# A change to a kernel

A Trainium2 kernel in Tile. Each change is traced through the code before it is run; then its result is given, and at the end why.

## The inputs

From the reference program:

~~~python
D_MODEL = 1024
BATCH = 1
SEQ = 512
DEPTH = 1
DEC_BATCH = 1
DEC_SEQ = 1024
PAST_LEN = 128
PLE_DIM = 256
SSD_WIDTH = 1024
SSD_HEAD_DIM = 64
SSD_HEADS = SSD_WIDTH // SSD_HEAD_DIM
SSD_GROUPS = 2
SSD_STATE = 128
SSD_CONV = 5
SSD_CHUNK = 128
XBC_WIDTH = SSD_WIDTH + 2 * SSD_GROUPS * SSD_STATE
HY_WIDTH = 1024
HY_GROUPS = 16
HY_SHORT = 3
HY_EMB = 33
HY_FILTER_HIDDEN = 64
HY_FAST_DECAY = 0.3
HY_SLOW_DECAY = 1.5
HY_DECAY_TARGET = 1e-2
MIX_WIDTH = SSD_WIDTH + HY_WIDTH
IN_COLS = SSD_WIDTH + XBC_WIDTH + 2 * SSD_HEADS + 3 * HY_WIDTH
FFN_HIDDEN = -(-8 * D_MODEL // (3 * 256)) * 256
EPS = 1e-6
kernel_name = "hymba_ssd_hyena_bidir_encoder"
~~~

The reference program's inputs, by name, type and shape:

~~~text
x_prompt: float32 [1, 512, 1024]
x_sample: float32 [1, 1024, 1024]
p_prompt: float32 [1, 1, 512, 256]
p_sample: float32 [1, 1, 1024, 256]
norm_mix_pre: float32 [1, 1024]
w_in: float32 [1, 1024, 5664]
ssd_conv_w: float32 [1, 5, 1536]
ssd_conv_b: float32 [1, 1536]
ssd_dt_bias: float32 [1, 2, 16]
ssd_a_log: float32 [1, 2, 16]
ssd_d: float32 [1, 16]
ssd_norm_w: float32 [1, 1024]
hy_conv_w: float32 [1, 3, 3072]
hy_conv_b: float32 [1, 3072]
hy_f_w1: float32 [1, 33, 64]
hy_f_b1: float32 [1, 64]
hy_f_w2: float32 [1, 64, 64]
hy_f_b2: float32 [1, 64]
hy_f_w3: float32 [1, 64, 64]
hy_f_b3: float32 [1, 64]
hy_f_w4: float32 [1, 64, 2048]
hy_f_freq: float32 [1, 64]
hy_bias: float32 [1, 1024]
hy_norm_w: float32 [1, 1024]
w_out: float32 [1, 2048, 1024]
norm_mix_post: float32 [1, 1024]
norm_ffn_pre: float32 [1, 1024]
w_gate: float32 [1, 1024, 2816]
w_up: float32 [1, 1024, 2816]
w_down: float32 [1, 2816, 1024]
norm_ffn_post: float32 [1, 1024]
ple_norm_pre: float32 [1, 1024]
w_ple_gate: float32 [1, 1024, 1024]
w_ple_proj: float32 [1, 256, 1024]
ple_norm_post: float32 [1, 1024]
~~~

## The kernel

This version passes the check below. Parts that the changes do not touch are left out, as marked.

~~~python
import functools
import math
from contextlib import ExitStack
import numpy as np
import concourse.bass as bass
import concourse.tile as tile
from concourse import mybir
from concourse.masks import make_identity
F32 = mybir.dt.float32
F32R = mybir.dt.float32r
BF16 = mybir.dt.bfloat16
AF = mybir.ActivationFunctionType
ALU = mybir.AluOpType
PSUM = bass.MemoryType.PSUM
D = 1024
LP, LS = 512, 1024
EPS = 1e-6
FFN = 2816
NF = FFN // 128
KAPPA = float(np.float32(math.sqrt(0.5)))
MAGIC = 12582912.0
TWO_PI = 2.0 * math.pi
# ... lines 23 to 25 left out
def shape_constants():
    out = {}
    for nm, L in (("p", LP), ("s", LS)):
        R = L // 128
# ... lines 30 to 34 left out
        cs = np.stack([np.cos(ang), np.sin(ang)], axis=2)
# ... lines 36 to 44 left out
        lo = math.log(1e-2) / 1.5
        hi = math.log(1e-2) / 0.3
# ... lines 47 to 54 left out
def urgent(f):
    @functools.wraps(f)
    def g(self, *a, **kw):
        with self.tc.high_priority():
            return f(self, *a, **kw)
    return g
class Seq:
    def __init__(self, nm, L, x, p, out):
        self.nm, self.L, self.x, self.p, self.out = nm, L, x, p, out
        self.R = L // 128
        self.nc = L // 128
        self.ng = L // 512
class Kern:
    def __init__(self, ctx, tc, ins, outs, cst):
        self.ctx, self.tc, self.nc, self.I, self.cst = ctx, tc, tc.nc, ins, cst
        self.P = Seq("p", LP, ins["x_prompt"][0], ins["p_prompt"][0, 0], outs[0][0])
        self.S = Seq("s", LS, ins["x_sample"][0], ins["p_sample"][0, 0], outs[1][0])
        self.n = 0
        for q in (self.P, self.S):
            d = lambda nm, shp: tc.dram_tile(shp, F32, name=f"{nm}_{q.nm}")
            L, R = q.L, q.R
# ... lines 76 to 87 left out
    def pool(self, name, bufs=1, side="left", **kw):
        return self.tc.tile_pool(name=name, bufs=bufs, side=side, **kw)
    def T(self, pool, shape, tag, dt=F32, bufs=None):
        self.n += 1
        if isinstance(pool, dict):
            pool, tag, bufs = pool[tag]
        kw = {} if bufs is None else {"bufs": bufs}
        return pool.tile(shape, dt, tag=tag, name=f"{tag}_{self.n}", **kw)
    def gps(self):
        return self.T(self.gpool, [128, 2, 512], "g")
    def stream(self, nm):
        self.apool, self.sp = self.pools[nm]
    def aps(self):
        return self.T(self.apool, [128, 512], "a")
    def setup(self):
        nc, I = self.nc, self.I
        cp = self.ctx.enter_context(self.pool("const"))
        self.wp = self.ctx.enter_context(self.pool("w", bufs=3))
        self.gpool = self.ctx.enter_context(self.pool("gps", bufs=2, space=PSUM))
        self.pools = {}
        for nm, n in (("m", 1), ("x", 3)):
            self.pools[nm] = (self.ctx.enter_context(self.pool("aps_" + nm, bufs=n, space=PSUM)),
                              self.ctx.enter_context(self.pool("small_" + nm, bufs=8)))
        self.stream("m")
        self.ident = self.T(cp, [128, 128], "ident")
        make_identity(nc, self.ident)
        self.nhalf = self.T(cp, [128, 32], "nhalf")
        nc.gpsimd.memset(self.nhalf, -0.5)
        self.tri = self.T(cp, [128, 3, 128], "tri")
        nc.sync.dma_start(self.tri, self.cst["tri"])
        def cols(tag, vecs):
            n = sum(v.shape[0] for v in vecs)
            st = self.T(cp, [128, 128], "cst_" + tag)
            nc.gpsimd.memset(st, 0.0)
            r = 0
            for v in vecs:
                k = v.shape[0]
                nc.scalar.dma_start(st[r:r + k, :], v)
                r += k
            ps = self.aps()
            nc.tensor.transpose(ps[:, 0:128], st, self.ident)
            t = self.T(cp, [128, 128], "cols_" + tag)
            nc.vector.tensor_copy(t, ps[:, 0:128])
            res, r = [], 0
            for v in vecs:
                k = v.shape[0]
                res.append(t[:, r:r + k])
                r += k
            assert n <= 128
            return res
        def ch(nm):
            return I[nm][0].rearrange("(k p) -> k p", p=128)
        (self.c_mixpre, self.c_ssdn, self.c_hyn, self.c_ffnpre, self.c_plepre, cw, cb) = cols(
            "a", [ch("norm_mix_pre"), ch("ssd_norm_w"), ch("hy_norm_w"), ch("norm_ffn_pre"),
                  ch("ple_norm_pre"), I["ssd_conv_w"][0].rearrange("w (k p) -> (w k) p", p=128),
                  ch("ssd_conv_b")])
        self.c_scw = cw.rearrange("p (w k) -> p w k", w=5)
        self.c_scb = cb
        hw, self.c_hcb = cols(
            "b", [I["hy_conv_w"][0].rearrange("w (k p) -> (w k) p", p=128), ch("hy_conv_b")])
        self.c_hcw = hw.rearrange("p (w k) -> p w k", w=3)
        def row(nm, src, n):
            t = self.T(cp, [128, n], nm)
            nc.scalar.dma_start(t, src.to_broadcast([128, n]))
            return t
        self.r_dtb = row("r_dtb", I["ssd_dt_bias"].rearrange("a d h -> a (d h)"), 32)
        alog = row("r_alog", I["ssd_a_log"].rearrange("a d h -> a (d h)"), 32)
        self.r_A = self.T(cp, [128, 32], "r_A")
        nc.scalar.activation(self.r_A, alog, AF.Exp)
        nc.vector.tensor_scalar(self.r_A, self.r_A, -1.0, None, ALU.mult)
        self.r_D = row("r_D", I["ssd_d"], 16)
        for q in (self.P, self.S):
            q.dt = self.T(cp, [128, q.nc, 32], "dt_" + q.nm)
    def load_w(self, src, a, b):
        nc = self.nc
        st = self.T(self.wp, [128, a, b], "wst")
        nc.sync.dma_start(st, src)
        hi = self.T(self.wp, [128, a, b], "whi", F32R)
        nc.scalar.activation(hi, st, AF.Copy)
        lo = self.T(self.wp, [128, a, b], "wlo", F32R)
        nc.gpsimd.tensor_tensor(out=lo, in0=st, in1=hi.bitcast(F32), op=ALU.subtract)
        return hi, lo
    def mm3(self, ps, l, r, first, last):
        nc = self.nc
        (lh, ll), (rh, rl) = l, r
        nc.tensor.matmul(ps, lh, rh, start=first, stop=False)
        nc.tensor.matmul(ps, lh, rl, start=False, stop=False)
        nc.tensor.matmul(ps, ll, rh, start=False, stop=last)
    def rstd(self, ss, n, w=1):
        nc = self.nc
        t = self.T(self.sp, [128, 16], "rs_t")
        nc.vector.tensor_scalar(t[:, :w], ss, 1.0 / n, EPS, ALU.mult, ALU.add)
        r = self.T(self.sp, [128, 16], "rs_r")
        nc.gpsimd.tensor_tensor(out=r[:, :w], in0=t[:, :w], in1=self.nhalf[:, :w], op=ALU.pow)
        return r[:, :w]
    def sumsq(self, pool, x):
        ss = self.T(self.sp, [128, 1], "ss")
        junk = self.T(pool, [128, x.shape[-1]], "junk", BF16, bufs=1)
        self.nc.scalar.activation(junk, x, AF.Square, accum_out=ss)
        return ss
    @urgent
    def norm_T(self, pool, xs, gain, uh, ul, off):
        nc = self.nc
        for x in xs:
            r = self.rstd(self.sumsq(pool, x), D)
            nc.vector.tensor_scalar(x, x, r, None, ALU.mult)
        for k in range(8):
            ps = self.aps()
            for j, x in enumerate(xs):
                nc.tensor.transpose(ps[:, j * 128:(j + 1) * 128], x[:, k * 128:(k + 1) * 128],
                                    self.ident)
            h = uh[:, k, off:off + 512]
            nc.scalar.activation(h, ps, AF.Copy, scale=gain[:, k:k + 1])
            nc.vector.scalar_tensor_tensor(ul[:, k, off:off + 512], ps, gain[:, k:k + 1],
                                           h.bitcast(F32), ALU.mult, ALU.subtract)
    @urgent
    def make_u(self, q, g, pool, upool):
        nc = self.nc
        uh = self.T(upool, [128, 8, 512], "uh", F32R)
        ul = self.T(upool, [128, 8, 512], "ul", F32R)
        xs = []
        for j in range(4):
            x = self.T(pool, [128, 1024], "tok" if j == 3 else "cv", bufs=2 if j == 3 else None)
            nc.sync.dma_start(x, q.x[g * 512 + j * 128:g * 512 + (j + 1) * 128, :])
            xs.append(x)
        self.norm_T(pool, xs, self.c_mixpre, uh, ul, 0)
        return uh, ul
    def win_T(self, q, u, c0, w=128):
        src = self.I["w_in"][0][:, c0:c0 + w].rearrange("(k p) m -> p k m", p=128)
        hi, lo = self.load_w(src, 8, w)
        ps = self.gps()
        for g in range(q.ng):
            uh, ul = u[g]
            for k in range(8):
                self.mm3(ps[:w, g, :], (hi[:, k, :], lo[:, k, :]), (uh[:, k], ul[:, k]),
                         k == 0, k == 7)
        return ps.rearrange("p a b -> p (a b)")[:w, :q.L]
    def conv(self, q, ps, out, wcol, bcol, width):
        nc = self.nc
        L, c = q.L, width // 2
        nc.scalar.activation(out, ps, AF.Identity, scale=wcol(c), bias=bcol)
        for w in range(width):
            d = w - c
            if d == 0:
                continue
            a, b = max(0, -d), L - max(0, d)
            nc.vector.scalar_tensor_tensor(out[:, a:b], ps[:, a + d:b + d], wcol(w), out[:, a:b],
                                           ALU.mult, ALU.add)
    def to_tokens(self, q, pool, srcs, dst, view):
        nc = self.nc
        n = len(srcs)
        t = self.T(pool, [128, n, 128], "tok", bufs=2)
        for i in range(0, n, 4):
            ps = self.aps()
            for j in range(4):
                nc.tensor.transpose(ps[:, j * 128:(j + 1) * 128], srcs[i + j], self.ident)
            nc.scalar.activation(t[:, i:i + 4, :], ps.rearrange("p (a b) -> p a b", a=4), AF.Copy)
        nc.scalar.dma_start(dst, t)
    def project(self, q, pool, u):
        nc, I = self.nc, self.I
        L = q.L
        def xbc(i):
            ps = self.win_T(q, u, 1024 + i * 128)
            c = self.T(pool, [128, L], "cv")
            self.conv(q, ps, c, lambda w: self.c_scw[:, w, i:i + 1], self.c_scb[:, i:i + 1], 5)
            nc.scalar.activation(c, c, AF.Silu)
            return c
        def chunks(c):
            return [c[:, j * 128:(j + 1) * 128] for j in range(q.nc)]
        for i in range(8, 12):
            c = xbc(i)
            if i < 10:
                nc.scalar.dma_start(q.bt[i - 8], c)
                self.to_tokens(q, pool, chunks(c), q.bk.rearrange("(c p) n -> p c n", p=128)[
                    :, :, (i - 8) * 128:(i - 7) * 128], None)
            else:
                nc.scalar.dma_start(q.ct[i - 10], c)
        ps = self.win_T(q, u, 2560, 32)
        dr = self.T(pool, [32, L], "tok", bufs=2)
        nc.scalar.activation(dr, ps, AF.Copy)
        ps = self.aps()
        for c in range(q.nc):
            nc.tensor.transpose(ps[:, c * 32:(c + 1) * 32], dr[:, c * 128:(c + 1) * 128], self.ident[0:32, 0:32])
        nc.vector.tensor_copy(q.dt, ps[:, :q.nc * 32].rearrange("p (c h) -> p c h", c=q.nc))
        for i in range(8):
            c = xbc(i)
            self.to_tokens(q, pool, chunks(c), q.xs.rearrange("(c p) n -> p c n", p=128)[
                :, :, i * 128:(i + 1) * 128], None)
        for i in range(4):
            ws = [self.load_w(I["w_in"][0][kh * 512:(kh + 1) * 512, i * 256:(i + 1) * 256].rearrange(
                "(k p) m -> p k m", p=128), 4, 256) for kh in range(2)]
            for b in range(q.nc // 4):
                pz = self.gps().rearrange("p a b -> p (a b)").rearrange("p (c n) -> p c n", c=4)
                for t in range(4):
                    s = slice(t * 128, (t + 1) * 128)
                    uh, ul = u[b]
                    for k in range(8):
                        hi, lo = ws[k // 4]
                        self.mm3(pz[:, t, :], (uh[:, k, s], ul[:, k, s]),
                                 (hi[:, k % 4, :], lo[:, k % 4, :]), k == 0, k == 7)
                zt = self.T(pool, [128, 4, 256], "tok", bufs=2)
                nc.scalar.activation(zt, pz, AF.Silu)
                nc.scalar.dma_start(q.z.rearrange("(c p) n -> p c n", p=128)[
                    :, b * 4:(b + 1) * 4, i * 256:(i + 1) * 256], zt)
    def project_hy(self, q, pool, u):
        nc = self.nc
        L, R = q.L, q.R
        for i in range(8):
            tl = []
            for part in (1, 2, 0):
                j = part * 8 + i
                ps = self.win_T(q, u, 2592 + j * 128)
                c = self.T(pool, [128, L], "cv")
                self.conv(q, ps, c, lambda w: self.c_hcw[:, w, j:j + 1], self.c_hcb[:, j:j + 1], 3)
                tl.append(c)
            x1, v, x0 = tl
            nc.gpsimd.tensor_tensor(out=x1, in0=x1, in1=v, op=ALU.mult)
            for src, dst in ((x1, q.g), (x0, q.x0)):
                sv = src.rearrange("p (m r) -> p r m", r=R)
                self.to_tokens(q, pool, [sv[:, r, :] for r in range(R)],
                               dst.rearrange("r m c -> m r c")[:, :, i * 128:(i + 1) * 128], None)
    def ssd(self, q):
        nc = self.nc
        C = q.nc
        with self.pool("ssdk_" + q.nm, side="right") as kp:
            with self.pool("ssdp_" + q.nm, side="right") as pp:
                prep = self.ssd_prep(q, kp, pp)
            with self.pool("ssd_" + q.nm, side="right") as sp:
                self.ssd_main(q, sp, *prep)
    def ssd_prep(self, q, kp, sp):
        nc = self.nc
        C = q.nc
        def dtile(tag, pool=None):
            return self.T(pool or sp, [128, C, 32], tag)
        def bc(r):
            return r.rearrange("p (o h) -> p o h", o=1).to_broadcast([128, C, 32])
# ... lines 324 to 369 left out
        nc.vector.tensor_tensor(out=dbf, in0=acs[:, :, 16:32], in1=acs[:, :, 0:16], op=ALU.subtract)
        nc.vector.tensor_scalar(nb, acs[:, :, 16:32], -1.0, None, ALU.mult)
        return dt, ea, et, wd, dbf, nb
    def ssd_main(self, q, sp, dt, ea, et, wd, dbf, nb):
        nc = self.nc
        C = q.nc
        if True:
            def hb(t):
                return t.rearrange("p (h o) -> p h o", o=1).to_broadcast([128, 8, 64])
            def h3(t):
                return t.rearrange("p (h e) -> p h e", h=8)
            def load(c, g, names):
                r = slice(c * 128, (c + 1) * 128)
                src = {"x": (q.xs[r, g * 512:(g + 1) * 512], 512), "z": (q.z[r, g * 512:(g + 1) * 512], 512),
                       "bk": (q.bk[r, g * 128:(g + 1) * 128], 128), "bt": (q.bt[g][:, r], 128),
                       "ct": (q.ct[g][:, r], 128)}
                res = []
                for nm in names:
                    s, w = src[nm]
                    t = self.T(sp, [128, w], "l" + nm, bufs=3 if nm in ("x", "ct", "bk") else 2)
                    nc.sync.dma_start(t, s)
                    res.append(t)
                return res
            def state(prev, nxt, x, bk, c, g, d):
                hs = slice(d * 16 + g * 8, d * 16 + g * 8 + 8)
                xw = self.T(sp, [128, 512], "xw", bufs=2)
                nc.gpsimd.tensor_tensor(out=h3(xw), in0=h3(x), in1=hb(wd[:, c, hs]), op=ALU.mult)
                ps = self.aps()
                nc.tensor.matmul(ps, bk, xw, start=True, stop=True)
                if prev is None:
                    nc.scalar.activation(nxt, ps, AF.Copy)
                else:
                    nc.vector.tensor_tensor(out=h3(nxt), in0=h3(prev), in1=hb(et[:, c, hs]), op=ALU.mult)
                    nc.vector.tensor_tensor(out=nxt, in0=nxt, in1=ps, op=ALU.add)
            def stage_a(c, g):
                rw = self.T(sp, [128, 2, 8, 128], "rw")
                for d in range(2):
                    nc.sync.dma_start(
                        rw[:, d], q.rows[d, c:c + 1, g * 8:(g + 1) * 8, :].to_broadcast([128, 8, 128]))
                xt, zt, bk, bt, ct = load(c, g, ("x", "z", "bk", "bt", "ct"))
                ps = self.aps()
                nc.tensor.matmul(ps[:, 0:128], bt, ct, start=True, stop=True)
                su, sl = self.T(sp, [128, 128], "su", bufs=2), self.T(sp, [128, 128], "sl", bufs=2)
                nc.vector.tensor_tensor(out=su, in0=ps[:, 0:128], in1=self.tri[:, 0, :], op=ALU.mult)
                nc.vector.tensor_tensor(out=sl, in0=ps[:, 0:128], in1=self.tri[:, 1, :], op=ALU.mult)
                E = self.T(sp, [128, 8, 128], "E", bufs=2)
                W = self.T(sp, [128, 8, 128], "W")
# ... lines 417 to 425 left out
                return xt, zt, bk, ct, E
            def stage_b(c, g, pb, pf, xt, zt, bk, ct, M):
                py = self.aps()
                for h in range(8):
                    nc.tensor.matmul(py[:, h * 64:(h + 1) * 64], M[:, h], xt[:, h * 64:(h + 1) * 64],
                                     start=True, stop=True)
                y = self.T(sp, [128, 512], "y", bufs=2)
                nc.gpsimd.tensor_tensor(out=h3(y), in0=h3(xt),
                                        in1=hb(self.r_D[:, g * 8:(g + 1) * 8]), op=ALU.mult)
                nc.vector.tensor_tensor(out=y, in0=y, in1=py, op=ALU.add)
                nf = None
                if c < C - 1:
                    nf = self.T(sp, [128, 512], "pf", bufs=2)
                    state(pf, nf, xt, bk, c, g, 0)
                for d, prev in ((0, pf), (1, pb[:, c, :] if c < C - 1 else None)):
                    if prev is None:
                        continue
                    po = self.aps()
                    nc.tensor.matmul(po, ct, prev, start=True, stop=True)
                    yo = self.T(sp, [128, 512], "yo")
                    hs = slice(d * 16 + g * 8, d * 16 + g * 8 + 8)
                    nc.vector.tensor_tensor(out=h3(yo), in0=h3(po), in1=hb(ea[:, c, hs]), op=ALU.mult)
                    nc.vector.tensor_tensor(out=y, in0=y, in1=yo, op=ALU.add)
                nc.vector.tensor_tensor(out=y, in0=y, in1=zt, op=ALU.mult)
                r = self.rstd(self.sumsq(sp, y), 512)
                nc.vector.tensor_scalar(y, y, r, None, ALU.mult)
                return nf, y
            def stage_c(c, g, y):
                pt = self.aps()
                mt = self.T(sp, [128, 4, 128], "mt", bufs=2)
                for j in range(4):
                    nc.tensor.transpose(pt[:, j * 128:(j + 1) * 128], y[:, j * 128:(j + 1) * 128], self.ident)
                for j in range(4):
                    k = g * 4 + j
                    nc.scalar.activation(mt[:, j], pt[:, j * 128:(j + 1) * 128], AF.Copy,
                                         scale=self.c_ssdn[:, k:k + 1])
                nc.scalar.dma_start(q.mix[g * 4:(g + 1) * 4, :, c * 128:(c + 1) * 128].rearrange(
                    "k p t -> p k t"), mt)
            units = [(c, g) for g in range(2) for c in range(C)]
            ready, done = {}, {}
            pb = pf = None
            for i in range(len(units) + 2):
                if i < len(units):
                    c, g = units[i]
                    ready[i] = stage_a(c, g)
                if 0 <= i - 1 < len(units):
                    c, g = units[i - 1]
                    if c == 0:
                        pf = None
                        pb = self.T(sp, [128, C, 512], "pb")
                        for cc in range(C - 1, 0, -1):
                            xt, bk = load(cc, g, ("x", "bk"))
                            state(None if cc == C - 1 else pb[:, cc, :], pb[:, cc - 1, :], xt, bk, cc, g, 1)
                    pf, done[i - 1] = stage_b(c, g, pb, pf, *ready.pop(i - 1))
                if 0 <= i - 2:
                    stage_c(*units[i - 2], done.pop(i - 2))
    def fwd(self, q, sp, fw, sig, out, need):
        nc = self.nc
        R = q.R
        V = nc.vector
        def tt(o, a, b, op):
            V.tensor_tensor(out=o, in0=a, in1=b, op=op)
        banks = {}
        def base(r0):
            ps = self.aps().rearrange("p (r c n) -> p r c n", r=2, c=2)
            for r in range(2):
                for c in range(2):
                    nc.tensor.matmul(ps[:, r, c], fw[:, r0 + r, c], sig[:, r0 + r], start=True, stop=True)
            return ps
        if R == 8:
            h4 = self.T(sp, [128, 4, 2, 128], "b4")
            for i in range(2):
                nc.scalar.activation(h4[:, 2 * i:2 * i + 2], base(4 + 2 * i), AF.Copy)
            sm = self.T(sp, [128, 2, 4, 2, 128], "b8", bufs=self.b8)
            for i in range(2):
# ... lines 501 to 504 left out
            X = sm[:, 0]
# ... lines 506 to 529 left out
            def comb(o, a, b, sgn):
                if ph == 0:
                    tt(o, a, b, ALU.add if sgn > 0 else ALU.subtract)
                else:
                    V.scalar_tensor_tensor(o, b, sgn * KAPPA, a, ALU.mult, ALU.add)
# ... lines 535 to 546 left out
    def inv(self, q, sp, Y):
        nc = self.nc
        R = q.R
        V = nc.vector
        def tt(o, a, b, op):
            V.tensor_tensor(out=o, in0=a, in1=b, op=op)
# ... lines 553 to 557 left out
        X = sm[:, 0]
        X8 = X.rearrange("p s c n -> p (s c) n")
        p0, p1, m0, n = (pm[:, 0, i] for i in range(4))
# ... lines 561 to 566 left out
        p0, p1, m0, n = (pm[:, 1, i] for i in range(4))
# ... lines 568 to 578 left out
        of = out.rearrange("p r c n -> p r (c n)")
# ... lines 580 to 585 left out
    def filt(self, q):
        nc, I = self.nc, self.I
        L, R = q.L, q.R
        with self.pool("filt_" + q.nm, bufs=1, side="right") as sp:
            with self.pool("filtm_" + q.nm, bufs=1, side="right") as mp:
                H, w4, br, fw = self.filt_mlp(q, sp, mp)
            with self.pool("filtw_" + q.nm, bufs=2, side="right") as wk:
                self.b8 = 2
                self.filt_spec(q, sp, wk, H, w4, br, fw)
    def filt_mlp(self, q, sp, mp):
        nc, I = self.nc, self.I
        L, R = q.L, q.R
        if True:
# ... lines 599 to 620 left out
            H = self.T(sp, [128, L], "H")
# ... lines 622 to 643 left out
    def filt_spec(self, q, sp, wk, H, w4, br, fw):
        nc = self.nc
        L, R = q.L, q.R
        if True:
            for b in range(8):
                cb = slice(b * 128, (b + 1) * 128)
                wn = self.T(sp, [128, R, 128], "wn", bufs=2)
                nc.sync.dma_start(wn, self.cst["win_" + q.nm][:, :, cb])
                Ks = self.T(sp, [128, R, 2, 128], "Ks")
                for i, need in enumerate(("cos", "sin")):
                    sg = self.T(sp, [128, R, 128], "sg")
                    for r0 in range(0, R, 4):
                        ps = self.aps().rearrange("p (r n) -> p r n", r=4)
                        for r in range(4):
                            rr = r0 + r
                            nc.tensor.matmul(ps[:, r], H[:, rr * 128:(rr + 1) * 128], w4[:, i, cb],
                                             start=True, stop=True)
                        nc.vector.tensor_tensor(out=sg[:, r0:r0 + 4], in0=ps, in1=wn[:, r0:r0 + 4], op=ALU.mult)
                    if i == 0:
                        nc.vector.tensor_tensor(out=sg[0:1, 0], in0=sg[0:1, 0], in1=br[:, cb], op=ALU.add)
                    self.fwd(q, wk, fw, sg, Ks, need)
                nc.gpsimd.dma_start(q.K[b], Ks.rearrange("p r c n -> p (r c n)"))
    def longconv(self, q):
        nc = self.nc
        L, R = q.L, q.R
        with self.pool("fft_" + q.nm, bufs=1, side="right") as base, \
                self.pool("fftw_" + q.nm, bufs=4, side="right") as sp:
            self.b8 = 4
            fw = self.T(base, [128, R, 2, 128], "fw")
            iv = self.T(base, [128, R, 2, 128], "iv")
            nc.sync.dma_start(fw, self.cst["fwd_" + q.nm])
            nc.sync.dma_start(iv, self.cst["inv_" + q.nm])
            def stage_f(b):
                gt = self.T(sp, [128, R, 128], "b4")
                nc.sync.dma_start(gt, q.g.rearrange("r m c -> m r c")[:, :, b * 128:(b + 1) * 128])
                return self.fwd(q, sp, fw, gt, None, "both")
            def stage_g(b, U):
                K = self.T(sp, [128, R, 2, 128], "K", bufs=1)
                nc.sync.dma_start(K.rearrange("p r c n -> p (r c n)"), q.K[b])
                V = self.T(sp, [128, R, 2, 128], "b8", bufs=self.b8)
                nc.gpsimd.tensor_tensor(out=V, in0=U, in1=K[:, :, ::-1], op=ALU.mult)
                nc.vector.tensor_tensor(out=K, in0=U, in1=K, op=ALU.mult)
                nc.vector.tensor_tensor(out=K[:, :, 0], in0=K[:, :, 0], in1=K[:, :, 1], op=ALU.subtract)
                nc.gpsimd.tensor_tensor(out=K[:, :, 1], in0=V[:, :, 0], in1=V[:, :, 1], op=ALU.add)
                X = self.inv(q, sp, K)
                x0 = self.T(sp, [128, R, 128], "b4")
                nc.sync.dma_start(x0, q.x0.rearrange("r m c -> m r c")[:, :, b * 128:(b + 1) * 128])
                for r0 in range(0, R, 4):
                    ps = self.aps().rearrange("p (r n) -> p r n", r=4)
                    for r in range(4):
                        for c in range(2):
                            nc.tensor.matmul(ps[:, r], iv[:, r0 + r, c], X[:, r0 + r, c],
                                             start=c == 0, stop=c == 1)
                    nc.vector.tensor_tensor(out=x0[:, r0:r0 + 4], in0=ps, in1=x0[:, r0:r0 + 4], op=ALU.mult)
                sq = self.T(sp, [128, R * 2, 64], "b4")
                y2 = x0.rearrange("p r (a e) -> p (r a) e", a=2)
                nc.scalar.activation(sq, y2, AF.Square)
                ss = self.T(self.sp, [128, 16], "hss")
                nc.vector.tensor_reduce(ss[:, :R * 2], sq, mybir.AxisListType.X, ALU.add)
                rs = self.rstd(ss[:, :R * 2], 64, R * 2)
                nc.vector.tensor_tensor(out=y2, in0=y2, in1=rs.rearrange("p (a o) -> p a o", o=1).to_broadcast(
                    [128, R * 2, 64]), op=ALU.mult)
                return x0
            def stage_h(b, y):
                mt = self.T(sp, [128, L], "b4")
                mv = mt.rearrange("p (m r) -> p r m", r=R)
                for r0 in range(0, R, 4):
                    ps = self.aps()
                    for r in range(4):
                        nc.tensor.transpose(ps[:, r * 128:(r + 1) * 128], y[:, r0 + r], self.ident)
                    nc.scalar.activation(mv[:, r0:r0 + 4], ps.rearrange("p (r n) -> p r n", r=4), AF.Copy,
                                         scale=self.c_hyn[:, b:b + 1])
                nc.scalar.dma_start(q.mix[8 + b], mt)
            U, Y = {}, {}
            for i in range(10):
                if i < 8:
                    U[i] = stage_f(i)
                if 0 <= i - 1 < 8:
                    Y[i - 1] = stage_g(i - 1, U.pop(i - 1))
                if i >= 2:
                    stage_h(i - 2, Y.pop(i - 2))
    def tok_gemm(self, lh, ll, nk, wsrc, krow0, evac):
        for nch in range(2):
            cs = slice(nch * 512, (nch + 1) * 512)
            pss = [self.gps(), self.gps()]
            for k0 in range(0, nk, 2):
                kn = min(2, nk - k0)
                hi, lo = self.load_w(wsrc[krow0 + k0 * 128:krow0 + (k0 + kn) * 128, cs].rearrange(
                    "(k p) n -> p k n", p=128), kn, 512)
                for k in range(kn):
                    kk = k0 + k
                    for t in range(4):
                        s = slice(t * 128, (t + 1) * 128)
                        self.mm3(pss[t // 2][:, t % 2], (lh[:, kk, s], ll[:, kk, s]), (hi[:, k], lo[:, k]),
                                 kk == 0, kk == nk - 1)
            for t in range(4):
                evac(nch, t, pss[t // 2][:, t % 2])
    @urgent
    def post(self, pool, acc, row, res, t0, dst):
        nc = self.nc
        rw = self.T(pool, [128, 1024], "row", bufs=1)
        nc.sync.dma_start(rw, self.I[row].to_broadcast([128, 1024]))
        for t in range(4):
            a = acc[:, t]
            r = self.rstd(self.sumsq(pool, a), D)
            rt = self.T(pool, [128, 1024], "t4", bufs=3)
            nc.sync.dma_start(rt, res[t0 + t * 128:t0 + (t + 1) * 128, :])
            nc.vector.scalar_tensor_tensor(a, a, r, rw, ALU.mult, ALU.mult)
            nc.vector.tensor_tensor(out=a, in0=a, in1=rt, op=ALU.add)
            nc.gpsimd.dma_start(dst[t0 + t * 128:t0 + (t + 1) * 128, :], a)
    def outproj(self, q, g, pool, acc, half, slot):
        nc = self.nc
        ts = slice(g * 512, (g + 1) * 512)
        mh = self.T(pool, [128, 8, 512], "uh" + slot, F32R)
        ml = self.T(pool, [128, 8, 512], "ul" + slot, F32R)
        for k in range(8):
            st = self.T(pool, [128, 512], "mst")
            nc.sync.dma_start(st, q.mix[half * 8 + k][:, ts])
            nc.scalar.activation(mh[:, k], st, AF.Copy)
            nc.vector.tensor_tensor(out=ml[:, k], in0=st, in1=mh[:, k].bitcast(F32), op=ALU.subtract)
        def evac(nch, t, ps):
            a = acc[:, t, nch * 512:(nch + 1) * 512]
            if half == 0:
                nc.scalar.activation(a, ps, AF.Copy)
            else:
                nc.vector.tensor_tensor(out=a, in0=a, in1=ps, op=ALU.add)
        self.tok_gemm(mh, ml, 8, self.I["w_out"][0], half * 1024, evac)
        if half == 1:
            self.post(pool, acc, "norm_mix_post", q.x, g * 512, q.h1)
    def new_acc(self, pool):
        return self.T(pool, [128, 4, 1024], "acc")
    def prep(self, pool, acc, gain, slot):
        uh = self.T(pool, [128, 8, 512], "uh" + slot, F32R)
        ul = self.T(pool, [128, 8, 512], "ul" + slot, F32R)
        self.norm_T(pool, [acc[:, t] for t in range(4)], gain, uh, ul, 0)
        return uh, ul
    def ffn(self, q, g, pool, u):
        nc, I = self.nc, self.I
        uh, ul = u
        acc2 = self.new_acc(pool)
        m0 = 0
        for si, cnt in enumerate((5, 5, 4, 4, 4)):
            hh = self.T(pool, [128, 5, 512], "hh", F32R, bufs=1)
            hl = self.T(pool, [128, 5, 512], "hl", F32R, bufs=1)
            for j in range(cnt):
                cs = slice((m0 + j) * 128, (m0 + j + 1) * 128)
                ps = self.gps()
                for i, w in enumerate((I["w_gate"][0], I["w_up"][0])):
                    hi, lo = self.load_w(w[:, cs].rearrange("(k p) m -> p k m", p=128), 8, 128)
                    for k in range(8):
                        self.mm3(ps[:, i], (hi[:, k], lo[:, k]), (uh[:, k], ul[:, k]), k == 0, k == 7)
                t = self.T(pool, [128, 512], "mst")
                nc.scalar.activation(t, ps[:, 0], AF.Silu)
                nc.vector.tensor_tensor(out=t, in0=t, in1=ps[:, 1], op=ALU.mult)
                nc.scalar.activation(hh[:, j], t, AF.Copy)
                nc.vector.tensor_tensor(out=hl[:, j], in0=t, in1=hh[:, j].bitcast(F32), op=ALU.subtract)
            def evac(nch, t, ps):
                a = acc2[:, t, nch * 512:(nch + 1) * 512]
                if si == 0:
                    nc.scalar.activation(a, ps, AF.Copy)
                else:
                    nc.vector.tensor_tensor(out=a, in0=a, in1=ps, op=ALU.add)
            self.tok_gemm(hh, hl, cnt, I["w_down"][0], m0 * 128, evac)
            m0 += cnt
        self.post(pool, acc2, "norm_ffn_post", q.h1, g * 512, q.h2)
    def ple_prep(self, q, g, pool, slot):
        acc = self.new_acc(pool)
        for t in range(4):
            self.nc.sync.dma_start(acc[:, t], q.h2[g * 512 + t * 128:g * 512 + (t + 1) * 128, :])
        return self.prep(pool, acc, self.c_plepre, slot)
    def ple(self, q, g, pool, u):
        nc, I = self.nc, self.I
        uh, ul = u
        ph = self.T(pool, [128, 2, 512], "hh", F32R, bufs=1)
        pl = self.T(pool, [128, 2, 512], "hl", F32R, bufs=1)
        pts = self.T(pool, [128, 4, 256], "t4", bufs=3)
        nc.sync.dma_start(pts, q.p[g * 512:(g + 1) * 512, :].rearrange("(t p) k -> p t k", p=128))
        for k in range(2):
            ps = self.aps()
            for t in range(4):
                nc.tensor.transpose(ps[:, t * 128:(t + 1) * 128], pts[:, t, k * 128:(k + 1) * 128], self.ident)
            nc.scalar.activation(ph[:, k], ps, AF.Copy)
            nc.vector.tensor_tensor(out=pl[:, k], in0=ps, in1=ph[:, k].bitcast(F32), op=ALU.subtract)
        ga = self.new_acc(pool)
        def ev_gate(nch, t, ps):
            nc.scalar.activation(ga[:, t, nch * 512:(nch + 1) * 512], ps, AF.Sigmoid)
        def ev_proj(nch, t, ps):
            a = ga[:, t, nch * 512:(nch + 1) * 512]
            nc.vector.tensor_tensor(out=a, in0=a, in1=ps, op=ALU.mult)
        self.tok_gemm(uh, ul, 8, I["w_ple_gate"][0], 0, ev_gate)
        self.tok_gemm(ph, pl, 2, I["w_ple_proj"][0], 0, ev_proj)
        return ga
    def ple_post(self, q, g, pool, ga):
        self.post(pool, ga, "ple_norm_post", q.h2, g * 512, q.out)
    def build(self):
        self.setup()
        P, S = self.P, self.S
        with self.pool("u", bufs=2) as up, self.pool("pj", bufs=3) as pj:
            up0 = self.make_u(P, 0, pj, up)
            self.stream("x")
            self.filt(P)
            self.filt(S)
            self.stream("m")
            self.project(P, pj, [up0])
            self.stream("x")
            self.ssd(P)
            self.stream("m")
            us0 = self.make_u(S, 0, pj, up)
            self.project_hy(P, pj, [up0])
            self.stream("x")
            self.longconv(P)
            self.stream("m")
            us = [us0, self.make_u(S, 1, pj, up)]
            self.project(S, pj, us)
            self.stream("x")
            self.ssd(S)
            self.stream("m")
            self.project_hy(S, pj, us)
            self.stream("x")
            self.longconv(S)
            self.stream("m")
        with self.pool("tail_p") as tp:
            pl = {t: (tp, t, n) for t, n in (("acc", 1), ("mst", 2), ("t4", 2), ("row", 1), ("junk", 1),
                                             ("hh", 1), ("hl", 1))}
            pl["uhA"] = pl["uhB"] = (tp, "uh", 1)
            pl["ulA"] = pl["ulB"] = (tp, "ul", 1)
            acc = self.new_acc(pl)
            self.outproj(P, 0, pl, acc, 0, "A")
            self.outproj(P, 0, pl, acc, 1, "A")
            self.ffn(P, 0, pl, self.prep(pl, acc, self.c_ffnpre, "A"))
        with self.pool("ts_u", side="right") as tu, self.pool("ts_h") as th, self.pool("ts_a") as ta, \
                self.pool("ts_t") as tt:
            pl = {t: (p, t, n) for p, t, n in ((ta, "acc", 3), (tu, "mst", 3), (tt, "t4", 3), (tt, "row", 1),
                                               (tt, "junk", 1), (th, "hh", 1), (th, "hl", 1), (tu, "uhA", 1),
                                               (tu, "ulA", 1), (tu, "uhB", 1), (tu, "ulB", 1))}
            a0, a1 = self.new_acc(pl), self.new_acc(pl)
            self.outproj(S, 0, pl, a0, 0, "A")
            self.outproj(S, 1, pl, a1, 0, "B")
            self.outproj(S, 0, pl, a0, 1, "A")
            u0 = self.prep(pl, a0, self.c_ffnpre, "B")
            self.outproj(S, 1, pl, a1, 1, "A")
            u1 = self.prep(pl, a1, self.c_ffnpre, "A")
            self.ffn(S, 0, pl, u0)
            u3p = self.ple_prep(P, 0, pl, "B")
            self.ffn(S, 1, pl, u1)
            u30 = self.ple_prep(S, 0, pl, "A")
            ga = self.ple(P, 0, pl, u3p)
            u31 = self.ple_prep(S, 1, pl, "B")
            self.ple_post(P, 0, pl, ga)
            ga = self.ple(S, 0, pl, u30)
            self.ple_post(S, 0, pl, ga)
            ga = self.ple(S, 1, pl, u31)
            self.ple_post(S, 1, pl, ga)
_INS = ["x_prompt", "x_sample", "p_prompt", "p_sample", "norm_mix_pre", "w_in", "ssd_conv_w", "ssd_conv_b",
# ... lines 898 to 901 left out
_OUTS = [((1, LP, D), "float32"), ((1, LS, D), "float32")]
def kernel(**inputs):
# ... lines 904 to 907 left out
    for name in _INS:
        a = np.ascontiguousarray(inputs[name])
        arrays[f"in_{name}"] = a
        ins[name] = nc.dram_tensor(f"in_{name}", a.shape, mybir.dt.from_np(a.dtype), kind="ExternalInput").ap()
    for name, a in shape_constants().items():
        a = np.ascontiguousarray(a)
        arrays[f"cst_{name}"] = a
        cst[name] = nc.dram_tensor(f"cst_{name}", a.shape, mybir.dt.from_np(a.dtype), kind="ExternalInput").ap()
    for i, (shape, dtype) in enumerate(_OUTS):
        outs.append(nc.dram_tensor(f"out_{i}", shape, mybir.dt.from_np(np.dtype(dtype)), kind="ExternalOutput").ap())
# ... lines 918 to 922 left out
~~~

## The check

Each version is built for the chip and then run in the instruction-level simulator with its race detector on. The run must end, and the outputs must be finite and agree with the reference within bounds. A version can fail by a data race, a semaphore race, a deadlock, NaN or inf, wrong values, a read of memory that it has not written, or a refusal by the build. The simulator fills memory that was never written with NaN and refuses most reads of bytes that still belong to an earlier tile. Tile gives a tile its slot at its first write; tiles of one tag take their slots in the order in which the code first writes them, while other ready work may be reordered; a deadlock over slots is found when the kernel is built. The race detector takes semaphore waits and drains, with what follows from them, as order. Queue order serves between TensorE's matmuls and transposes, except in the row-tile case below; on another engine it does not order a compute instruction's write after an earlier compute instruction's read, whatever the distance. It also counts as data races, when nothing orders them, two engines on one PSUM bank and 32-partition quadrant, reads included; two matmuls from different row tiles of one tiling mode into one bank and quadrant; and two Pool instructions in which different Q7 cores both read or both write the same 16 partitions, the cores being counted from each operand's start partition. A wait on an engine's compute instruction covers its earlier compute instructions. Most reads of SBUF or PSUM bytes last written under another tensor's name are refused, padding included.

## Change 1, to the kernel above

~~~diff
--- before.py
+++ after.py
@@ -107,7 +107,7 @@
         self.pools = {}
         for nm, n in (("m", 1), ("x", 3)):
             self.pools[nm] = (self.ctx.enter_context(self.pool("aps_" + nm, bufs=n, space=PSUM)),
-                              self.ctx.enter_context(self.pool("small_" + nm, bufs=8)))
+                              self.ctx.enter_context(self.pool("small_" + nm, bufs=6)))
         self.stream("m")
         self.ident = self.T(cp, [128, 128], "ident")
         make_identity(nc, self.ident)
@@ -192,7 +192,9 @@
             r = self.rstd(self.sumsq(pool, x), D)
             nc.vector.tensor_scalar(x, x, r, None, ALU.mult)
         for k in range(8):
-            ps = self.aps()
+            if k % 2 == 0:
+                pair = self.gps()
+            ps = pair[:, k % 2]
             for j, x in enumerate(xs):
                 nc.tensor.transpose(ps[:, j * 128:(j + 1) * 128], x[:, k * 128:(k + 1) * 128],
                                     self.ident)
@@ -207,14 +209,15 @@
         ul = self.T(upool, [128, 8, 512], "ul", F32R)
         xs = []
         for j in range(4):
-            x = self.T(pool, [128, 1024], "tok" if j == 3 else "cv", bufs=2 if j == 3 else None)
+            x = self.T(pool, [128, 1024], "cv")
             nc.sync.dma_start(x, q.x[g * 512 + j * 128:g * 512 + (j + 1) * 128, :])
             xs.append(x)
         self.norm_T(pool, xs, self.c_mixpre, uh, ul, 0)
         return uh, ul
-    def win_T(self, q, u, c0, w=128):
-        src = self.I["w_in"][0][:, c0:c0 + w].rearrange("(k p) m -> p k m", p=128)
-        hi, lo = self.load_w(src, 8, w)
+    def load_win(self, c0, w=128):
+        return self.load_w(self.I["w_in"][0][:, c0:c0 + w].rearrange("(k p) m -> p k m", p=128), 8, w)
+    def win_T(self, q, u, c0, w=128, pre=None):
+        hi, lo = pre or self.load_win(c0, w)
         ps = self.gps()
         for g in range(q.ng):
             uh, ul = u[g]
@@ -243,11 +246,30 @@
                 nc.tensor.transpose(ps[:, j * 128:(j + 1) * 128], srcs[i + j], self.ident)
             nc.scalar.activation(t[:, i:i + 4, :], ps.rearrange("p (a b) -> p a b", a=4), AF.Copy)
         nc.scalar.dma_start(dst, t)
-    def project(self, q, pool, u):
+    def project_z(self, q, pool, u, blocks):
+        nc, I = self.nc, self.I
+        for i in range(4):
+            ws = [self.load_w(I["w_in"][0][kh * 512:(kh + 1) * 512, i * 256:(i + 1) * 256].rearrange(
+                "(k p) m -> p k m", p=128), 4, 256) for kh in range(2)]
+            for b in blocks:
+                pz = self.gps().rearrange("p a b -> p (a b)").rearrange("p (c n) -> p c n", c=4)
+                uh, ul = u[b]
+                for t in range(4):
+                    s = slice(t * 128, (t + 1) * 128)
+                    for k in range(8):
+                        hi, lo = ws[k // 4]
+                        self.mm3(pz[:, t, :], (uh[:, k, s], ul[:, k, s]),
+                                 (hi[:, k % 4, :], lo[:, k % 4, :]), k == 0, k == 7)
+                zt = self.T(pool, [128, 4, 256], "tok", bufs=2)
+                nc.scalar.activation(zt, pz, AF.Silu)
+                nc.scalar.dma_start(q.z.rearrange("(c p) n -> p c n", p=128)[
+                    :, b * 4:(b + 1) * 4, i * 256:(i + 1) * 256], zt)
+    def project(self, q, pool, u, pre=()):
         nc, I = self.nc, self.I
         L = q.L
+        pre = list(pre)
         def xbc(i):
-            ps = self.win_T(q, u, 1024 + i * 128)
+            ps = self.win_T(q, u, 1024 + i * 128, pre=pre.pop(0) if pre else None)
             c = self.T(pool, [128, L], "cv")
             self.conv(q, ps, c, lambda w: self.c_scw[:, w, i:i + 1], self.c_scb[:, i:i + 1], 5)
             nc.scalar.activation(c, c, AF.Silu)
@@ -273,22 +295,6 @@
             c = xbc(i)
             self.to_tokens(q, pool, chunks(c), q.xs.rearrange("(c p) n -> p c n", p=128)[
                 :, :, i * 128:(i + 1) * 128], None)
-        for i in range(4):
-            ws = [self.load_w(I["w_in"][0][kh * 512:(kh + 1) * 512, i * 256:(i + 1) * 256].rearrange(
-                "(k p) m -> p k m", p=128), 4, 256) for kh in range(2)]
-            for b in range(q.nc // 4):
-                pz = self.gps().rearrange("p a b -> p (a b)").rearrange("p (c n) -> p c n", c=4)
-                for t in range(4):
-                    s = slice(t * 128, (t + 1) * 128)
-                    uh, ul = u[b]
-                    for k in range(8):
-                        hi, lo = ws[k // 4]
-                        self.mm3(pz[:, t, :], (uh[:, k, s], ul[:, k, s]),
-                                 (hi[:, k % 4, :], lo[:, k % 4, :]), k == 0, k == 7)
-                zt = self.T(pool, [128, 4, 256], "tok", bufs=2)
-                nc.scalar.activation(zt, pz, AF.Silu)
-                nc.scalar.dma_start(q.z.rearrange("(c p) n -> p c n", p=128)[
-                    :, b * 4:(b + 1) * 4, i * 256:(i + 1) * 256], zt)
     def project_hy(self, q, pool, u):
         nc = self.nc
         L, R = q.L, q.R
@@ -386,7 +392,7 @@
                 res = []
                 for nm in names:
                     s, w = src[nm]
-                    t = self.T(sp, [128, w], "l" + nm, bufs=3 if nm in ("x", "ct", "bk") else 2)
+                    t = self.T(sp, [128, w], "l" + nm, bufs=3 if nm in ("ct", "bk") else 2)
                     nc.sync.dma_start(t, s)
                     res.append(t)
                 return res
@@ -452,7 +458,7 @@
                 return nf, y
             def stage_c(c, g, y):
                 pt = self.aps()
-                mt = self.T(sp, [128, 4, 128], "mt", bufs=2)
+                mt = self.T(sp, [128, 4, 128], "mt")
                 for j in range(4):
                     nc.tensor.transpose(pt[:, j * 128:(j + 1) * 128], y[:, j * 128:(j + 1) * 128], self.ident)
                 for j in range(4):
@@ -667,7 +673,7 @@
         nc = self.nc
         L, R = q.L, q.R
         with self.pool("fft_" + q.nm, bufs=1, side="right") as base, \
-                self.pool("fftw_" + q.nm, bufs=4, side="right") as sp:
+                self.pool("fftw_" + q.nm, bufs=3, side="right") as sp:
             self.b8 = 4
             fw = self.T(base, [128, R, 2, 128], "fw")
             iv = self.T(base, [128, R, 2, 128], "iv")
@@ -722,20 +728,26 @@
                     Y[i - 1] = stage_g(i - 1, U.pop(i - 1))
                 if i >= 2:
                     stage_h(i - 2, Y.pop(i - 2))
-    def tok_gemm(self, lh, ll, nk, wsrc, krow0, evac):
+    def tok_gemm(self, lh, ll, nk, wsrc, krow0, evac, last=False):
         for nch in range(2):
             cs = slice(nch * 512, (nch + 1) * 512)
             pss = [self.gps(), self.gps()]
+            units = []
             for k0 in range(0, nk, 2):
                 kn = min(2, nk - k0)
-                hi, lo = self.load_w(wsrc[krow0 + k0 * 128:krow0 + (k0 + kn) * 128, cs].rearrange(
-                    "(k p) n -> p k n", p=128), kn, 512)
-                for k in range(kn):
-                    kk = k0 + k
-                    for t in range(4):
-                        s = slice(t * 128, (t + 1) * 128)
-                        self.mm3(pss[t // 2][:, t % 2], (lh[:, kk, s], ll[:, kk, s]), (hi[:, k], lo[:, k]),
-                                 kk == 0, kk == nk - 1)
+                units.append((k0, kn) + self.load_w(wsrc[krow0 + k0 * 128:krow0 + (k0 + kn) * 128, cs].rearrange(
+                    "(k p) n -> p k n", p=128), kn, 512))
+                if last and nch == 1 and k0 + 4 >= nk:
+                    if k0 + 2 < nk:
+                        continue
+                for t in range(4):
+                    s = slice(t * 128, (t + 1) * 128)
+                    for u0, un, hi, lo in units:
+                        for k in range(un):
+                            kk = u0 + k
+                            self.mm3(pss[t // 2][:, t % 2], (lh[:, kk, s], ll[:, kk, s]), (hi[:, k], lo[:, k]),
+                                     kk == 0, kk == nk - 1)
+                units = []
             for t in range(4):
                 evac(nch, t, pss[t // 2][:, t % 2])
     @urgent
@@ -767,7 +779,7 @@
                 nc.scalar.activation(a, ps, AF.Copy)
             else:
                 nc.vector.tensor_tensor(out=a, in0=a, in1=ps, op=ALU.add)
-        self.tok_gemm(mh, ml, 8, self.I["w_out"][0], half * 1024, evac)
+        self.tok_gemm(mh, ml, 8, self.I["w_out"][0], half * 1024, evac, half == 1)
         if half == 1:
             self.post(pool, acc, "norm_mix_post", q.x, g * 512, q.h1)
     def new_acc(self, pool):
@@ -788,10 +800,12 @@
             for j in range(cnt):
                 cs = slice((m0 + j) * 128, (m0 + j + 1) * 128)
                 ps = self.gps()
-                for i, w in enumerate((I["w_gate"][0], I["w_up"][0])):
-                    hi, lo = self.load_w(w[:, cs].rearrange("(k p) m -> p k m", p=128), 8, 128)
-                    for k in range(8):
-                        self.mm3(ps[:, i], (hi[:, k], lo[:, k]), (uh[:, k], ul[:, k]), k == 0, k == 7)
+                ws = [self.load_w(w[:, cs].rearrange("(k p) m -> p k m", p=128), 8, 128)
+                      for w in (I["w_gate"][0], I["w_up"][0])]
+                for c in ((slice(0, 256), slice(256, 512)) if m0 + j == 0 else (slice(0, 512),)):
+                    for i, (hi, lo) in enumerate(ws):
+                        for k in range(8):
+                            self.mm3(ps[:, i, c], (hi[:, k], lo[:, k]), (uh[:, k, c], ul[:, k, c]), k == 0, k == 7)
                 t = self.T(pool, [128, 512], "mst")
                 nc.scalar.activation(t, ps[:, 0], AF.Silu)
                 nc.vector.tensor_tensor(out=t, in0=t, in1=ps[:, 1], op=ALU.mult)
@@ -803,7 +817,7 @@
                     nc.scalar.activation(a, ps, AF.Copy)
                 else:
                     nc.vector.tensor_tensor(out=a, in0=a, in1=ps, op=ALU.add)
-            self.tok_gemm(hh, hl, cnt, I["w_down"][0], m0 * 128, evac)
+            self.tok_gemm(hh, hl, cnt, I["w_down"][0], m0 * 128, evac, si == 4)
             m0 += cnt
         self.post(pool, acc2, "norm_ffn_post", q.h1, g * 512, q.h2)
     def ple_prep(self, q, g, pool, slot):
@@ -825,26 +839,30 @@
             nc.scalar.activation(ph[:, k], ps, AF.Copy)
             nc.vector.tensor_tensor(out=pl[:, k], in0=ps, in1=ph[:, k].bitcast(F32), op=ALU.subtract)
         ga = self.new_acc(pool)
+        def ev_proj(nch, t, ps):
+            nc.scalar.activation(ga[:, t, nch * 512:(nch + 1) * 512], ps, AF.Copy)
         def ev_gate(nch, t, ps):
-            nc.scalar.activation(ga[:, t, nch * 512:(nch + 1) * 512], ps, AF.Sigmoid)
-        def ev_proj(nch, t, ps):
             a = ga[:, t, nch * 512:(nch + 1) * 512]
-            nc.vector.tensor_tensor(out=a, in0=a, in1=ps, op=ALU.mult)
-        self.tok_gemm(uh, ul, 8, I["w_ple_gate"][0], 0, ev_gate)
+            sg = self.T(pool, [128, 512], "mst")
+            nc.scalar.activation(sg, ps, AF.Sigmoid)
+            nc.vector.tensor_tensor(out=a, in0=a, in1=sg, op=ALU.mult)
         self.tok_gemm(ph, pl, 2, I["w_ple_proj"][0], 0, ev_proj)
+        self.tok_gemm(uh, ul, 8, I["w_ple_gate"][0], 0, ev_gate, True)
         return ga
     def ple_post(self, q, g, pool, ga):
         self.post(pool, ga, "ple_norm_post", q.h2, g * 512, q.out)
     def build(self):
         self.setup()
         P, S = self.P, self.S
-        with self.pool("u", bufs=2) as up, self.pool("pj", bufs=3) as pj:
+        with self.pool("u", bufs=2) as up, self.pool("pj", bufs=4) as pj:
             up0 = self.make_u(P, 0, pj, up)
+            pre = [self.load_win(2048 + i * 128) for i in range(3)]
             self.stream("x")
             self.filt(P)
             self.filt(S)
             self.stream("m")
-            self.project(P, pj, [up0])
+            self.project(P, pj, [up0], pre)
+            self.project_z(P, pj, [up0], [0])
             self.stream("x")
             self.ssd(P)
             self.stream("m")
@@ -853,8 +871,10 @@
             self.stream("x")
             self.longconv(P)
             self.stream("m")
+            self.project_z(S, pj, [us0], [0])
             us = [us0, self.make_u(S, 1, pj, up)]
             self.project(S, pj, us)
+            self.project_z(S, pj, us, [1])
             self.stream("x")
             self.ssd(S)
             self.stream("m")
~~~

### Trace

1. The diff in order.
- `small_m` and `small_x`: 8 slots to 6 (tags `ss`, `rs_t`, `rs_r`, `hss`).
- `norm_T`: output moves from an `aps` bank to halves of a `gps` tile (2 banks).
- `make_u`: the fourth token tile moves from tag `tok` to `cv`.
- `load_win` is split from `win_T`, which gains `pre`.
- `project_z` is cut out of `project`, with a list of blocks; `project` takes `pre`.
- `load` in `ssd_main`: tag `lx` 3 slots to 2; `lct` and `lbk` stay at 3.
- `stage_c`: tag `mt` 2 slots to the pool default, 1.
- `fftw` pool: 4 to 3 (tag `b4`).
- `tok_gemm`: `last` flag, units gathered, t loop outside k.
- `outproj` and `ffn` pass `last`; `ffn` gathers two weights and halves the columns of the first tile.
- `ple`: projection first, gate second through an `mst` tile.
- `build`: `pj` 3 to 4, three weights loaded ahead, `project_z` calls.

2. `small` pools. In `norm_T`, `r = self.rstd(self.sumsq(pool, x), D)` is consumed by the next `tensor_scalar`. Each tag has one live tile per trip in the printed lines, so 6 slots serve.

3. `norm_T` PSUM. `if k % 2 == 0: pair = self.gps()` gives k=0,1 one tile, k=6,7 the fourth. `pair[:, k % 2]` is [128,512] fp32, one whole bank, with four transposes of 128 columns. Both halves are read by ScalarE and VectorE, then the tile is free. Does a caller hold both `gps` slots across it? `tok_gemm` evacuates `pss` before `post` and `prep`; `win_T` results are consumed by `conv` or, for the 32 columns from 2560, by the `AF.Copy` into `dr`. None is held in code order.

4. `make_u`. Four `cv` tiles are alive together, because the k loop reads all `xs`. `pj` now has `bufs=4`, so they fit exactly. `project_hy` needs three. In bytes `cv` adds 4 KiB; `ssd` sheds 2 KiB of `lx` and 2 KiB of `mt`, and `fftw` sheds a `b4` slot. The filter pools cannot be totalled because `filt_mlp` is partly left out.

5. Weights ahead. `pre = [self.load_win(2048 + i * 128) for i in range(3)]` gives columns 2048, 2176, 2304. `xbc(8)` wants 1024+1024=2048, `xbc(9)` 2176, `xbc(10)` 2304; `pre.pop(0)` hands them out in that order, and `xbc(11)` loads its own. Three tiles of `wst`, `whi`, `wlo` fill three slots. No printed line of `filt` calls `load_w`; `filt_mlp` is partly left out.

6. `project_z`. P has nc=4, block [0]. S has nc=8: `[0]` with `[us0]` gives `u[0]`, and `[1]` with `us` gives `u[1]`. Rows `b*4:(b+1)*4` cover 0 to 7, four i cover 1024 columns, all before `ssd(S)`. `up` has two slots: us1 takes up0's, whose last reader `project_hy(P)` precedes.

7. `lx`. The writes are `t = self.T(sp, [128, w], "l" + nm, bufs=3 if nm in ("ct", "bk") else 2)` and `nc.sync.dma_start(t, s)`. Run `ssd(P)`, C=4, units (0,0),(1,0),(2,0),(3,0),(0,1)...
- i=0: `stage_a(0, 0)` loads lx#1, returned as `xt` and kept in `ready[0]`.
- i=1: `stage_a(1, 0)` loads lx#2, kept in `ready[1]`. Both slots are taken.
- Still i=1: `units[0]` has c=0, so `for cc in range(C - 1, 0, -1)` runs first: cc=3, `xt, bk = load(cc, g, ("x", "bk"))` wants lx#3.

Can lx#1 or lx#2 be released before lx#3 is written? lx#2 is read by `stage_b(1, 0)`, at i=2. lx#1 is read by `stage_b(0, 0)`, called after the cc loop: by the `py` matmuls, by `in0=h3(xt)`, and by `state(pf, nf, xt, ...)`.

8. Might the scheduler move those reads of lx#1 ahead of the cc loop? They need nothing from `pb`, so data alone permits it. The tag order does not. `py = self.aps()` and the `ps = self.aps()` inside `state` are both tag `a` of `aps_x`; the cc=3 `ps` is written earlier in code than `py`, so it takes its slot first. Its matmul reads `xw`, which reads lx#3. The `xw` tag has the same order: the cc loop's three come before `stage_b`'s. Hence lx#3 waits for lx#1's release, that waits for the `py` matmuls, `py` waits behind cc=3's `ps`, and that waits for lx#3. It is a closed circle. Three free `aps_x` banks do not break it, since the order within the tag is what blocks.

9. Cross-check with `lbk`, which has the same pattern: lbk#1 and lbk#2 held, lbk#3 for the cc loop. It keeps 3 slots, exactly the count needed, and the old `lx` also had 3. `lz` and `lbt` at 2 are not loaded in the cc loop. `stage_a` is partly left out, but the return and reads of `xt` are printed, so unseen lines cannot shorten lx#1's life.

10. Remaining places. `mt` with one slot: the next `stage_c` waits for the store, which depends on nothing later. `b4` with 3, in printed lines: at `stage_g`, Y[i-2], x0 and sq make 3; at `stage_h`, two Y and `mt` make 3; `fwd` and `inv` are partly left out.

11. `tok_gemm`. nk=8, `last`, nch=1: k0=4 continues (8>=8, 6<8), k0=6 multiplies both units; two weights of three slots. nk=4: k0=0 continues, k0=2 runs both. Each t owns one bank, with kk=0 first and kk=nk-1 last.

12. `ffn` halves. Columns 0:256 of bank i finish all 8 k before 256:512 starts there. The Trainium skill's PSUM page says a starting matmul clears the bank's written bits but not its data, so the finished half stays. Both halves are read only after the last matmul.

13. `ple`. `ev_proj` writes all of `ga` by Copy before `ev_gate` multiplies it by `sg`; `mst` has 3 slots and is free after each use. The product is the same.

14. Weighing. The one fault found is the `lx` circle of steps 7 and 8, met in the first `ssd(P)` and not avoidable by reordering, because tag order fixes it. It concerns slots, so it should surface while the kernel is built. The forecast is a deadlock.

Verdict before the run: it deadlocks (chance of passing: 4 in 100).

### Result

The version deadlocked.

~~~text
DeadlockException: Deadlock detected!
Tile lx_559_2990 (needed by I-2991, InstDMACopy from kernel.py::396) is waiting for a slot of tag 'lx' of pool 'ssd_p' (bufs=2); all of that tag's slots are held by lx_537_2884, lx_548_2938.
Tile lbk_564_3001 (needed by I-3002, InstDMACopy from kernel.py::396) is waiting for a slot of tag 'lbk' of pool 'ssd_p' (bufs=3); all of that tag's slots are held by lbk_539_2888, lbk_550_2942, lbk_560_2992.
Tile lz_584_3056 (needed by I-3057, InstDMACopy from kernel.py::396) is waiting for a slot of tag 'lz' of pool 'ssd_p' (bufs=2); all of that tag's slots are held by lz_538_2886, lz_549_2940.
Tile lct_613_3165 (needed by I-3166, InstDMACopy from kernel.py::396) is waiting for a slot of tag 'lct' of pool 'ssd_p' (bufs=3); all of that tag's slots are held by lct_541_2892, lct_552_2946, lct_587_3062.
Tile lbt_638_3266 (needed by I-3267, InstDMACopy from kernel.py::396) is waiting for a slot of tag 'lbt' of pool 'ssd_p' (bufs=2); all of that tag's slots are held by lbt_586_3060, lbt_612_3163.
Tile rw_608_3154 (needed by I-3155, InstDMACopy from kernel.py::413) is waiting for a slot of tag 'rw' of pool 'ssd_p' (bufs=1); all of that tag's slots are held by rw_582_3051.
Tile E_591_3070 (needed by I-3072, InstTensorScalarPtr from kernel.py::425) is waiting for a slot of tag 'E' of pool 'ssd_p' (bufs=2); all of that tag's slots are held by E_545_2900, E_556_2954.
Tile whi_2148_11889 (needed by I-11890, InstActivation from kernel.py::166) is waiting for a slot of tag 'whi' of pool 'w' (bufs=3); all of that tag's slots are held by whi_2139_11799, whi_2142_11829, whi_2145_11859.
Tile wst_2158_11983 (needed by I-11984, InstDMACopy from kernel.py::164) is waiting for a slot of tag 'wst' of pool 'w' (bufs=3); all of that tag's slots are held by wst_2147_11887, wst_2152_11923, wst_2155_11953.
[cut]
~~~

## Trying a fix

Steps 7 and 8 of the trace found this circle. In the message, `lx_559_2990` is the first cc-loop load; `lx_537_2884` and `lx_548_2938` are the tiles of units (0,0) and (1,0), filling both slots. The listing is cut. The loop must precede those loads.

~~~diff
--- before.py
+++ after.py
@@ -474,4 +474,9 @@
                 if i < len(units):
                     c, g = units[i]
+                    if c == 0:
+                        pb = self.T(sp, [128, C, 512], "pb")
+                        for cc in range(C - 1, 0, -1):
+                            xt, bk = load(cc, g, ("x", "bk"))
+                            state(None if cc == C - 1 else pb[:, cc, :], pb[:, cc - 1, :], xt, bk, cc, g, 1)
                     ready[i] = stage_a(c, g)
                 if 0 <= i - 1 < len(units):
@@ -479,8 +484,4 @@
                     if c == 0:
                         pf = None
-                        pb = self.T(sp, [128, C, 512], "pb")
-                        for cc in range(C - 1, 0, -1):
-                            xt, bk = load(cc, g, ("x", "bk"))
-                            state(None if cc == C - 1 else pb[:, cc, :], pb[:, cc - 1, :], xt, bk, cc, g, 1)
                     pf, done[i - 1] = stage_b(c, g, pb, pf, *ready.pop(i - 1))
                 if 0 <= i - 2:
~~~

At i=0 the loop holds no unit's `lx`; at i=C it holds only that of unit (C-1, 0), so its loads can recycle the other slot. The new `pb` waits for `stage_b(C - 2, 0)`, earlier in code, and `stage_b(C - 1, 0)` reads no `pb`. The slot counts and bytes stay. The remaining risk is a fault hidden behind this one, likely in `b4` with three slots, where lines are left out. Chance of passing: 80 in 100.

The patched version passed the check.

The run confirms that the slot circle is gone and shows no further fault in the simulator; the patched version was not run on a chip. The patch cures the fault for the check: the `cc` loop meets at most one held `lx`. It keeps the lower slot counts and gives up only the old tag order, in which `stage_a(0, g)` and `stage_a(1, g)` and, for the second group, also `stage_b(C - 1, 0)` and `stage_c` of unit (C-2, 0) came before the loop. A third `lx` slot would cost 2 KiB; it was not run with the rest of this change.

## Why change 1 failed

The deciding rule is stated with the check: tiles of one tag are first written in code order, while other ready work may be reordered. So reads of a held tile that are free by data can still wait behind earlier tiles of the tags `a` and `xw`. That link comes from the order of the code, not from a printed line of the message. Before the change, `bufs=3 if nm in ("x", "ct", "bk")` protected these lines.

On a chip. The build stops while the instructions are being ordered, so no program exists and nothing reaches a chip.

The trace in hindsight. Steps 7 and 8 decided it and hold: the third `lx` request comes while `ready` keeps two, and `py`, `ps` and `xw` close the circle. The printed message shows the first part; the code's order supports the second.

Steps 4, 5, 9 and 10 rest partly on left-out lines, as the trace says for the most part. The patched version leaves those changes and slot counts alone and passes, so the doubts over space, `b4`, `mt` and the `norm_T` pairs are settled, in the simulator only. The count of exactly three for `lbk` in step 9 belongs to the failing version; in the patched version the moved loop no longer needs the third slot.

To carry over. When a change lowers `bufs` of a tag in a software-pipelined loop, count the tiles that earlier stages still hold at each place that loads the tag, including a side loop run before the consuming stage. Then check whether the holders' readers need slots of tags that the waiting load's own consumers take first.
